# A change to a kernel

A Trainium2 kernel in Tile. Each change is traced through the code before it is run; then its result is given, and at the end why.

## The inputs

From the reference program:

~~~python
D_MODEL = 1024
BATCH = 1
SEQ = 256
DEPTH = 2
N_A_LAYERS = (DEPTH + 1) // 2
N_C_LAYERS = DEPTH // 2
D_FF = 4 * D_MODEL
EPS = 1e-6
NEG = -1e30
CONV_WIDTH = D_MODEL // 2
CONV_GROUPS = 8
CONV_K = 3
MLA_HEADS = 8
MLA_NOPE = 64
MLA_ROPE = 32
MLA_V = 64
MLA_KV_RANK = 256
MLA_Q_RANK = 3 * MLA_KV_RANK
ROPE_THETA = 10000.0
MLA_Q_BLOCK = 128
A_IN = 3 * CONV_WIDTH + MLA_Q_RANK + MLA_KV_RANK + MLA_ROPE
A_MIX = CONV_WIDTH + MLA_HEADS * MLA_V
NSA_HEADS = 16
NSA_GROUPS = 4
NSA_REP = NSA_HEADS // NSA_GROUPS
NSA_DH = 64
CMP_LEN = 32
CMP_STRIDE = 16
SLC_LEN = 64
N_SEL = 16
WINDOW = 512
NSA_Q_BLOCK = 32
FORCE_BONUS = 1e4
KV_W = NSA_GROUPS * NSA_DH
C_MIX = NSA_HEADS * NSA_DH
C_IN = C_MIX + 6 * KV_W + 3 * NSA_HEADS
CHUNK = 64
N_META = 16
PAD_FRONT = 128 - N_META
Q_BLOCK = 128
NORM_EPS = 1e-6
NEG_INF = -1e30
A_HEADS = 8
A_DIM = 64
IDX_HEADS = 8
IDX_DIM = 64
IDX_SCALE = (IDX_DIM ** -0.5) * (IDX_HEADS ** -0.5)
TOPK_MAX = 256
B_HEADS = 4
B_DK = 64
B_DV = 128
def setup_inputs(seed=0):
    out = dict(first_inputs(seed))
    for name, value in second_inputs(seed + 1).items():
        if name != "x":
            out[name + "_2"] = value
    return out
def setup_inputs(seed=0):
    import zlib
    import numpy as np
    out = dict(_drawn_inputs(seed))
    spreads = {}
    factors = {'a_q_norm': 6.515,
     'a_kv_norm': 4.178,
     'c_cmp_pe_k': 8.0,
     'rel_bias_2': 8.0,
     'norm_g_2': 3.895,
     'final_g_2': 2.878,
     'gla_gate_b_2': 5.421}
    for name, (base, spread) in spreads.items():
        noise = np.random.default_rng([zlib.crc32(name.encode()), seed]).standard_normal(out[name].shape)
        drawn = base * np.exp(spread * noise) if base else spread * noise
        out[name] = __import__('jax').numpy.asarray(drawn.astype(out[name].dtype))
    for name, factor in factors.items():
        out[name] = (out[name] * factor).astype(out[name].dtype)
    return out
~~~

## The kernel

This version passes the check below. Parts that the changes do not touch are left out, as marked.

~~~python
import math
from contextlib import ExitStack, nullcontext
import numpy as np
import concourse.bacc as _bacc
import concourse.bass as bass
import concourse.tile as _tile
from concourse import mybir
F32 = mybir.dt.float32
F32R = mybir.dt.float32r
AF = mybir.ActivationFunctionType
OP = mybir.AluOpType
AX = mybir.AxisListType
PSUM = bass.MemoryType.PSUM
D = 1024
SEQ = 256
# ... lines 16 to 19 left out
AHEAD, RAWS, PARTS = 4, 3, 8
# ... lines 21 to 36 left out
def _const_a():
    f = np.float32
    half = 16
    inv = np.power(f(10000.0), -np.arange(half, dtype=f) / f(half)).astype(f)
# ... lines 41 to 61 left out
def _const_c():
# ... lines 63 to 71 left out
    for p, hs in enumerate(_nsa_heads()):
        for gg, h in enumerate(hs):
# ... lines 74 to 118 left out
def _const_cd():
    f = np.float32
    inv = np.power(f(10000.0), -np.arange(32, dtype=f) / f(32)).astype(f)
# ... lines 122 to 142 left out
def _prep_2(o, meta, rel_bias, norm_g, final_g, w_ab, w2, gb, w_out_ab, w_cd, w_out_cd):
    o["metaT"] = np.ascontiguousarray(meta.T.reshape(8, 128, META).transpose(1, 0, 2)).reshape(128, 8 * META)
    aq, ak, av, ag, iq, ik, iw, bq, bk, bv, bg, ba = np.split(
# ... lines 146 to 150 left out
    rb = np.zeros((128, 8), np.float32)
    rb[:32] = rel_bias
    g2 = np.zeros((128, 256), np.float32)
    g2[96:112] = w2
    o["ab_s"] = np.concatenate([rb, g2, _cols(gb), _cols(norm_g[0]), _cols(norm_g[1])], 1)
    o["cab"] = _const_ab()
    cq, ck, cv, cg, dq, dk, dv, dg = np.split(w_cd, np.cumsum([256, 256, 512, 512, 512, 512, 512]).tolist(), 1)
    o["cd_in"] = _tiles(np.concatenate([dk, dq, dv, dg, ck, cq, cv, cg], 1))
    o["cd_out"] = _pairs(w_out_cd)
    o["fg"] = np.ascontiguousarray(np.broadcast_to(final_g, (128, D)))
    o["ccd"], o["cdec"] = _const_cd()
def prep(x, norm_mix_pre, norm_mix_post, norm_mlp_pre, norm_mlp_post, mlp_w1, mlp_w2, a_w_in,
# ... lines 163 to 168 left out
    o["ca"] = _const_a()
    gains = []
    for l in range(2):
        for g in (norm_mix_pre, norm_mix_post, norm_mlp_pre, norm_mlp_post):
            gains.append(_cols(g[l]))
    gains.append(_cols(a_q_norm[0]))
    gains.append(_cols(a_kv_norm[0]))
    for i in range(3):
        gains.append(_cols(a_conv_w[0, i]))
    o["gains"] = np.concatenate(gains, 1)
    w = a_w_in[0]
    wg_b, wg_c, whv, wcq, wckv, wkr = np.split(w, np.cumsum([512, 512, 512, 768, 256]).tolist(), 1)
# ... lines 181 to 211 left out
        a, b = at[1].start, at[1].stop
        h = a // self.w
        return self.tiles[h][:, a - self.w * h:b - self.w * h]
class Stream:
    def __init__(self, tc, raw, hi, lo, blocks):
        self.tc, self.nc, self.pools = tc, tc.nc, (raw, hi, lo)
        self.counts, self.halves = [], []
        for ap, w in blocks:
            n = -(-w // 1024)
# ... lines 221 to 231 stand in the diff
            self.nc.sync.dma_start(raw[:, p], ap[:, p])
            if between:
                between(i)
        with ExitStack() as c:
            for i in self.after:
                c.enter_context(self.tc.issue_after(i))
            self.count += 1
            e = self.nc.gpsimd if self.share and self.count % self.share == 0 else self.nc.vector
            for p in pieces:
                self.last = self.nc.scalar.activation(hi[:, p], raw[:, p], AF.Copy).ins
                e.tensor_tensor(lo[:, p], raw[:, p], hi[:, p].bitcast(F32), op=OP.subtract)
        self.ready.append((hi, lo))
# ... lines 244 to 248 left out
    def take(self, ahead=None):
# ... lines 250 to 252 left out
        self.fill(AHEAD if ahead is None else ahead)
        return Block([h for h, _ in b]), Block([l for _, l in b])
T_SEQ = ((0, 128), (128, 256))
T_ALL = ((0, 128), (128, 256), (144, 272))
HALVES = slice(0, 64), slice(64, 128)
class K:
    def __init__(self, ctx, tc, i, out, stop=None, dump=None):
        self.tc, self.nc, self.i, self.out, self.stop, self.dump = tc, tc.nc, i, out, stop, dump or {}
        pool = lambda n, b, **k: ctx.enter_context(tc.tile_pool(name=n, bufs=b, **k))
# ... lines 262 to 264 left out
        self.np_ = pool("norm", 2)
        self.raw, self.hi, self.lo = pool("raw", RAWS), pool("hi", PARTS), pool("lo", PARTS)
        self.dram = pool("dram", 1, space=bass.MemoryType.DRAM)
        self.pools = {"d": pool("pd", 2, space=PSUM), "m": pool("pm", 2, space=PSUM), "w": pool("pw", 4, space=PSUM)}
    def psum(self, which):
        return self.pools[which].tile([128, 512], F32, tag="p" + which, name="p" + which)
# ... lines 271 to 279 left out
    def hilo(self, hi, lo, src):
        self.nc.scalar.activation(hi, src, AF.Copy)
        self.nc.vector.tensor_tensor(lo, src, hi.bitcast(F32), op=OP.subtract)
    def start(self):
        nc, cp, i = self.nc, self.cp, self.i
        self.mhalf = cp.tile([128, 8], F32, name="mhalf")
        nc.vector.memset(self.mhalf, -0.5)
        self.gains = cp.tile([128, i["gains"].shape[1]], F32, name="gains")
        x = self.xt(SEQ, "x0")
# ... lines 289 to 292 left out
        with self.tc.tile_pool(name="warm", bufs=1) as wp:
# ... lines 294 to 309 left out
        return t[:, :8 * n].rearrange("p (k n) -> p k n", k=8)
    def xt(self, n, name):
        t = self.xp.tile([128, 8 * T2], F32, tag="x", name=name)
        return t[:, :8 * n].rearrange("p (k n) -> p k n", k=8)
    def row(self, n, tag="r", **k):
        return self.np_.tile([128, T2], F32, tag=tag, name=tag, **k)[:, :n]
    def pair(self, n, tag, **k):
        t = self.np_.tile([128, 2 * T2], F32, tag=tag, name=tag, **{"bufs": 3, **k})
        return t[:, :2 * n].rearrange("p (k n) -> p k n", k=2)
# ... lines 319 to 325 stand in the diff
    def columns(self, ps, sq, tiles, first, last):
        for k in range(sq.shape[1]):
            for j, (a, b) in enumerate(tiles):
                self.mm(ps[:, j:j + 1], sq[:, k, a:b], self.mean, first and k == 0 and j == 0,
                        last and k == sq.shape[1] - 1)
    def rows(self, row, rc, tiles):
        for j, (a, b) in enumerate(tiles):
            self.mm(row[:, a:b], rc[:, j:j + 1].broadcast_to([128, 128]), self.ident)
    def rstd(self, srcs, scale):
        ps = self.psum("m")
        for i, s in enumerate(srcs):
            self.columns(ps[:, 508:510], s, T_SEQ, i == 0, i == len(srcs) - 1)
        rc = self.power(ps[:, 508:510], scale)
        self.rows(ps, rc, T_SEQ)
        return ps[:, :SEQ]
    def square(self, x, n):
        d = self.pair(n, "sq", bufs=4)
        self.nc.scalar.activation(d, x, AF.Square)
        return d
    def total(self, sqs):
        for s in sqs[1:]:
            self.nc.gpsimd.tensor_tensor(sqs[0], sqs[0], s, op=OP.add)
        self.nc.gpsimd.tensor_tensor(sqs[0][:, 0], sqs[0][:, 0], sqs[0][:, 1], op=OP.add)
        return sqs[0][:, :1]
    def split(self, x, g, xh, xl):
        hi = self.nc.scalar.activation(xh, x, AF.Copy, scale=g).ins
        self.nc.vector.scalar_tensor_tensor(xl, x, g, xh.bitcast(F32), op0=OP.mult, op1=OP.subtract)
        return hi
    def enter(self, x, g, n):
        xh, xl = self.xg("xh", F32R, n), self.xg("xl", F32R, n)
        self.sqs, self.tiles = [], (T_SEQ if n == SEQ else T_ALL, None)
        for k in range(8):
            self.split(x[:, k], g[:, k:k + 1], xh[:, k], xl[:, k])
# ... lines 359 to 362 left out
        with self.tc.issue_after(last):
            self.sqs = [self.square(x[:, k:k + 2], n) for k in range(0, 8, 2)]
        return xh, xl
    def lead(self, two, third, hx, lx, n, outer=True):
        tiles, meta = self.tiles
        off = n - tiles[-1][1]
        ps = self.psum("m")
        sums = ps[:, 508:508 + len(tiles)]
        rc = None
        def stats(k):
            nonlocal rc
            if k == 6:
                self.columns(sums, self.total(self.sqs), tiles, True, True)
                with self.tc.high_priority():
                    rc = self.power(sums, 1.0)
        self.proj(*two, hx, lx, outer=outer, hook=stats)
        r = self.row(n)
        def rows(k):
            if k == LEADK:
                with self.tc.high_priority():
                    self.rows(ps[:, off:], rc, tiles)
                    if meta is not None:
                        self.mm(ps[:, :META], meta.broadcast_to([META, 128]), self.ident[:META, :META])
                    self.nc.scalar.activation(r, ps[:, :n], AF.Copy)
        third(rows)
        return rc, r
    def done(self, i, n, acc):
        nc = self.nc
        g, name = self.post
        if i == 0:
            self.sqs, self.sums = [], self.psum("m")
            if name:
                self.xn = self.xt(SEQ, name)
        if i % 2 == 0:
            self.sq = self.pair(SEQ, "sq", bufs=4)
        s = self.sq[:, i % 2:i % 2 + 1]
        self.last = nc.scalar.activation(s[:, 0], acc, AF.Square).ins
        self.sqs.append(s)
        add = lambda e, a, b: e.tensor_tensor(self.sqs[a], self.sqs[a], self.sqs[b], op=OP.add)
# ... lines 402 to 408 left out
        else:
            nc.scalar.activation(self.xn[:, n], acc, AF.Copy, scale=g[:, n:n + 1])
    def cross(self, x, g2, xh, xl, meta=None):
        nc, xn = self.nc, self.xn
        ps = self.sums
        self.scratch = self.psum("d")
        self.columns(ps[:, 508:510], self.sqs[6], T_SEQ, True, False)
        self.busy(BUSY[0])
        self.columns(ps[:, 508:510], self.sqs[4], T_SEQ, False, False)
        self.columns(ps[:, 508:510], self.sqs[7], T_SEQ, False, True)
        rc = self.power(ps[:, 508:510], 1.0)
        self.st.after = [self.first, self.last]
        self.st.fill(len(self.st.ready) + GAPFILL)
        self.busy(BUSY[1])
        self.rows(ps, rc, T_SEQ)
        self.busy(BUSY[2])
        row = ps[:, :SEQ]
        self.sqs, self.tiles = [], (T_SEQ, meta)
        prev = None
        def after(f, *args, **kw):
            nonlocal prev
            with self.tc.issue_after(prev) if prev is not None else nullcontext():
# ... lines 431 to 436 left out
        for k in range(8):
# ... lines 438 to 441 left out
            last = nc.scalar.activation(xh[:, k], xn[:, k], AF.Copy, scale=g2[:, k:k + 1]).ins
            after(nc.vector.scalar_tensor_tensor, xl[:, k], xn[:, k], g2[:, k:k + 1], xh[:, k].bitcast(F32),
                  op0=OP.mult, op1=OP.subtract)
            if k % 2:
                self.sqs.append(self.square(xn[:, k - 1:k + 1], SEQ))
        self.st.after = [prev, last]
# ... lines 448 to 454 left out
    def meta(self, g):
        nc = self.nc
        x4 = self.xt(T2, "x4")
# ... lines 458 to 461 left out
        t = self.pair(SEQ, "sq", bufs=4)[:, :, :8 * META].rearrange("p a (k n) -> p a k n", k=8)
        nc.vector.tensor_tensor(t[:, 0], x, g[:, :, None].broadcast_to([128, 8, META]), op=OP.mult)
        nc.scalar.activation(h, t[:, 0], AF.Copy)
        nc.vector.tensor_tensor(xl[:, :, :META], t[:, 0], h.bitcast(F32), op=OP.subtract)
        nc.scalar.activation(t[:, 1], x, AF.Square)
        ps = self.psum("m")[:META, :1]
        self.columns(ps, t[:, 1], ((0, META),), True, True)
        return x4, xh, xl, self.power(ps, 1.0)
    def banks(self):
        return [self.psum("w").rearrange("p (t n) -> p t n", t=2) for _ in range(4)]
    def acc_block(self, acc, w, ah, al, first, last):
        hi, lo = w
        for i, n in enumerate((0, 2, 4, 6, 1, 3, 5, 7) if last else range(8)):
            for k in range(2):
                s = slice((k * 8 + n) * 128, (k * 8 + n) * 128 + 128)
                self.mm3(acc[n // 2][:, n % 2], hi[:, s], lo[:, s], ah[k], al[k], first and k == 0 and n % 2 == 0,
# ... lines 478 to 485 left out
    def proj(self, outs, ws, xh, xl, kt=8, hook=None, outer=False, order=None):
        tiles = [(m, o, st, *w) for ot, w in zip(outs, ws) for m, (o, st) in enumerate(ot)]
        ks = order or range(kt)
        for k, t in [(k, t) for k in ks for t in tiles] if outer else [(k, t) for t in tiles for k in ks]:
            m, o, st, hi, lo = t
            s = slice((m * kt + k) * 128, (m * kt + k) * 128 + 128)
            self.mm3(o, hi[:, s], lo[:, s], xh(k), xl(k), st and k == ks[0], k == ks[-1])
            if hook and t is tiles[-1 if outer else 0]:
                hook(k)
    def take2(self, n, xh, xl, kt=8):
        ws = [self.st.take() for _ in range(n)]
        zs = [self.psum("d").rearrange("p (t n) -> p t n", t=2) for _ in range(n)]
        self.proj([[(z[:, 0], True), (z[:, 1], False)] for z in zs], ws,
                  lambda k: xh[:, k], lambda k: xl[:, k], kt)
        return zs
    def tiles2(self, n, xh, xl, s=slice(0, T2), banks="dd"):
        ws = [self.st.take() for _ in range(n)]
        ps = [[self.psum(b)[:, :s.stop - s.start] for b in banks[2 * i:2 * i + 2]] for i in range(n)]
        self.proj([[(p, True) for p in pp] for pp in ps], ws, lambda k: xh[:, k, s], lambda k: xl[:, k, s])
        return [p for pp in ps for p in pp]
    def mlp(self, xh, xl, before=None):
        nc = self.nc
        with self.tc.tile_pool(name="mlp", bufs=2) as mp:
            hs, res = {}, None
            def hidden(j, z, rb):
                a = mp.tile([128, 2, SEQ], F32, tag="a", name="a")
                nc.vector.scalar_tensor_tensor(a, z, 0.0, rb, op0=OP.max, op1=OP.mult)
                h = mp.tile([128, 2, SEQ], F32, tag="h", name="h")
                nc.scalar.activation(h, a, AF.Square)
                hh = mp.tile([128, 2, SEQ], F32R, tag="hh", name="hh", bufs=4)
                hl = mp.tile([128, 2, SEQ], F32R, tag="hl", name="hl", bufs=4)
                self.hilo(hh, hl, h)
                hs[j] = (hh, hl)
            zs, r = self.lead2(xh, xl)
            rb = r[:, None, :].broadcast_to([128, 2, SEQ])
            for j in range(4):
                hidden(j, zs[j], rb)
            acc = self.banks()
            for j in range(16):
                if 4 <= j + 1 < 16:
                    hidden(j + 1, self.take2(1, xh, xl)[0], rb)
# ... lines 527 to 531 left out
    def lead2(self, xh, xl, outer=True):
        zs = [self.psum(b).rearrange("p (t n) -> p t n", t=2) for b in "ddww"]
        outs = [[(z[:, 0], True), (z[:, 1], False)] for z in zs]
# ... lines 535 to 539 left out
        rc, r = self.lead((outs[:2], ws), rest, hx, lx, SEQ, outer)
        self.rc = rc
        return zs, r
    @staticmethod
    def mlp_blocks(w1, w2):
        b = [(w1[j], 2048) for j in range(4)]
        for j in range(16):
            if 4 <= j + 1 < 16:
                b.append((w1[j + 1], 2048))
            b.append((w2[j], 2048))
        return b
    def blocks_a(self):
        f = self.full
        a, q = f("a_in"), f("a_q")
        return a[:4] + f("a_kr") + a[4:6] + [(self.i["a_kv"], 2048)] + [
            b for p in range(3) for b in (q[p], a[6 + p])] + [a[9], q[3]] + f("a_out")
    def layer_a(self, xh, xl):
        nc, tc = self.nc, self.tc
        G = self.gains
# ... lines 559 to 585 stand in the diff
            kr = lp.tile([128, SEQ], F32, name="kr")
            nc.vector.tensor_tensor(kr, z, r, op=OP.mult)
            z2 = self.psum("w")[:, :SEQ]
            self.mm(z2, perm, kr)
            k1 = l2.tile([128, SEQ], F32, tag="gc", name="k1")
            nc.vector.tensor_tensor(k1, z2, ksin, op=OP.mult)
            nc.vector.tensor_tensor(kr, kr, kcos, op=OP.mult)
            nc.vector.tensor_tensor(kr, kr, k1, op=OP.add)
            held = {}
            def conv_tile(t, z):
# ... lines 596 to 600 left out
                elif kind == 1:
# ... lines 602 to 607 left out
                    nc.scalar.activation(y, u[:, 0:SEQ], AF.Copy, scale=cw[:, i:i + 1])
# ... lines 609 to 613 left out
                else:
                    y = held["y"]
                    nc.vector.tensor_tensor(y, y, z, op=OP.mult)
                    self.hilo(mh[:, i], ml[:, i], y)
# ... lines 618 to 622 left out
            conv(1)
            kt = lp.tile([128, 8, SEQ], F32, name="kt")
            qt = lp.tile([128, 8, SEQ], F32, name="qt")
            vt = lp.tile([128, 2, 512], F32, name="vt")
            hi, lo = self.st.take()
            for b in range(2):
                z = self.psum("d").rearrange("p (t n) -> p t n", t=2)
                for j in range(2):
                    m = 2 * b + j
# ... lines 632 to 639 stand in the diff
                z = self.psum("d")
                ts = slice(t * 128, t * 128 + 128)
# ... lines 642 to 648 stand in the diff
                    nc.vector.tensor_tensor(qt[:, 2 * p + e], z[:, e], tq[e], op=OP.mult)
                if p == 3:
                    acc = self.banks()
                self.mla_pair(p, qt, kt, vt, mask, mh, ml, l3, "d" if p == 3 else "w")
                if p < 3:
                    conv(2 + p)
# ... lines 655 to 660 stand in the diff
        pts = []
        for e in range(2):
            h = 2 * p + e
            s = self.psum(bank)
            self.mm(s[:, 0:128], qt[:, h, 0:128], kt[:, h, 0:128], True, False)
            self.mm(s[:, 128:384], qt[:, h, 128:256], kt[:, h], False, True)
            sm = l3.tile([128, 384], F32, tag="sm", name="sm")
            st = l3.tile([128, 4], F32, tag="st", name="st")
            for q, (a, b) in enumerate(((0, 128), (128, 384))):
                nc.vector.tensor_tensor_reduce(sm[:, a:b], s[:, a:b], mask[:, a:b], scale=1.0, scalar=3e38,
                                               op0=OP.add, op1=OP.min, accum_out=st[:, q:q + 1])
                nc.scalar.activation(sm[:, a:b], sm[:, a:b], AF.Exp, scale=-1.0, bias=st[:, q:q + 1],
                                     accum_out=st[:, 2 + q:3 + q])
            nc.vector.reciprocal(st[:, 2:4], st[:, 2:4])
            for q, (a, b) in enumerate(((0, 128), (128, 384))):
# ... lines 676 to 682 left out
            else:
                nc.scalar.activation(ps, pt[:, :384], AF.Copy)
            pts.append(ps)
        o = self.psum("m")
        for e in range(2):
            c = (2 * p + e) * 64
            self.mm(o[64 * e:64 * e + 64, 0:256], vt[:, 0, c:c + 64], pts[e][:, 0:256], True, False)
        for e in range(2):
            c = (2 * p + e) * 64
            self.mm(o[64 * e:64 * e + 64, 128:256], vt[:, 1, c:c + 64], pts[e][:, 256:384], False, True)
        self.hilo(mh[:, 4 + p], ml[:, 4 + p], o[:, :256])
# ... lines 694 to 697 left out
    def layer_c(self, xh, xl):
        nc, tc = self.nc, self.tc
        with tc.tile_pool(name="lc", bufs=1) as lp, tc.tile_pool(name="lc2", bufs=2) as l2:
            tile = lambda shape, name: lp.tile(shape, F32, name=name)
            w1 = [l2.tile([128, 1024], F32, tag="q2", name=f"w1{a}", bufs=3) for a in range(2)]
# ... lines 703 to 707 left out
            qt = self.xt(SEQ, "qt")
            kh = lp.tile([128, 2, 2, 512], F32R, name="kh")
            kl = lp.tile([128, 2, 512], F32R, name="kl")
            vt, gt, rq = tile([128, 2, 512], "vt"), tile([128, 2, 3, 16], "gt"), tile([128, SEQ], "rq")
            kbd, vbd = tile([128, 2, 32], "kbd"), tile([128, 2, 2, 64], "vbd")
            pct = tile([128, 2, 2, 128], "pct")
            zs, r = self.lead2(xh, xl)
            rc, rb = self.rc, r[:, None, :].broadcast_to([128, 2, SEQ])
            nc.vector.tensor_scalar(rq, r, -0.125, None, op0=OP.mult)
            blk = self.nsa_blocks(zs[:2], rb, cw, lp)
            for gp in range(2):
                k = l2.tile([128, 512], F32, tag="pm1", name="kcat", bufs=3)
                kcat = k.rearrange("p (kt b n) -> p kt b n", kt=2, b=2)
                for b in range(2):
                    nc.vector.tensor_tensor(kcat[:, :, b], zs[2 + b][:, gp].rearrange("p (kt n) -> p kt n", kt=2),
                                            r.rearrange("p (kt n) -> p kt n", kt=2), op=OP.mult)
                for gg, h in enumerate(HALVES):
                    nc.scalar.activation(kh[h, gp, gg], k[h], AF.Copy)
                    nc.vector.tensor_tensor(kl[h, gp], k[h], kh[h, gp, gg].bitcast(F32), op=OP.subtract)
                    nc.scalar.activation(kh[HALVES[1 - gg], gp, gg], k[h], AF.Copy)
            q2, pts = {}, {}
            def queries(j):
                q = qt[:, 2 * j:2 * j + 2]
                nc.vector.tensor_tensor(q, self.take2(1, xh, xl)[0], rq[:, None, :].broadcast_to([128, 2, SEQ]), op=OP.mult)
                q2[j] = l2.tile([128, 2, 2, SEQ], F32R, tag="q2", name="q2", bufs=3)
                for gg, h in enumerate(HALVES):
                    nc.scalar.activation(q2[j][h, gg], q[h], AF.Copy)
                    nc.vector.tensor_tensor(q2[j][HALVES[1 - gg], gg], q[h], q2[j][h, gg].bitcast(F32),
                                            op=OP.subtract)
            def values():
                zv = [self.psum("d"), self.psum("d")]
                for hf in range(2):
                    hi, lo = self.st.take()
                    for k in range(4):
                        s = slice(512 * k, 512 * k + 512)
                        for t in range(2):
                            ts = slice(128 * t, 128 * t + 128)
                            kk = 4 * hf + k
                            self.mm3(zv[t], xh[:, kk, ts], xl[:, kk, ts], hi[:, s], lo[:, s], kk == 0, kk == 7)
                for t in range(2):
                    nc.scalar.activation(vt[:, t], zv[t], AF.Copy, scale=rc[:, t:t + 1])
            def scores(p, bank="w"):
                pts[p] = self.nsa_scores(p, q2[p // 2][:, :, p % 2], kh, kl, gt, l2, bank)
            out = lambda p: self.nsa_out(p, pts.pop(p), vt, vbd, pct, mh, ml)
            cmp = lambda ps, gp: self.nsa_cmp(ps, gp, qt, kbd, cs, gt, pct, l2)
            queries(0)
            self.nsa_gates(xh, xl, r, cs[:, 512:514], gt, lp)
            scores(0)
            self.nsa_compress(self.psum("d"), blk, w1, cw, cs[:, 514:516], kbd, vbd, lp)
            mh = lp.tile([128, 8, SEQ], F32R, tag="mh", name="mh")
            ml = lp.tile([128, 8, SEQ], F32R, tag="ml", name="ml")
# ... lines 759 to 777 left out
    def nsa_gates(self, xh, xl, r, has, gt, lp):
# ... lines 779 to 781 left out
        ge = lp.tile([48, SEQ], F32, name="ge")
        nc.vector.tensor_tensor(ge, z[0:48], r[0:48], op=OP.mult)
        nc.scalar.activation(ge, ge, AF.Exp, scale=-1.0)
# ... lines 785 to 792 left out
    def nsa_blocks(self, zs, rb, cw, lp):
        nc = self.nc
        blk = []
        for a, z in enumerate(zs):
            t = lp.tile([128, 2048], F32, tag="mh" if a == 0 else "ml", name=f"zz{a}")
# ... lines 798 to 800 left out
            for gg, s in enumerate(HALVES):
                nc.vector.tensor_tensor(zg[0:64, :, gg, :], z[s], rb[s], op=OP.mult)
            nc.scalar.activation(zz[64:128, :, 0:255], zz[0:64, :, 1:256], AF.Copy)
            zv = zz.rearrange("p g (n s) -> p s g n", s=16)
            pe = cw[:, 16 * a:16 * a + 16]
            for hf in range(2):
                for g in range(4):
                    nc.gpsimd.tensor_tensor(
                        b[:, 8 * hf:8 * hf + 8, g], zv[:, 0:16:2, g, hf:hf + 15],
                        pe[:, 8 * hf:8 * hf + 8, None].broadcast_to([128, 8, 15]), op=OP.add)
            blk.append(b)
        return blk
    def nsa_compress(self, ps, blk, w1, cw, half, kbd, vbd, lp):
# ... lines 814 to 819 left out
        u = lp.tile([128, 60], F32, name="u")
        e = lp.tile([128, 60], F32, name="e")
        hd = lp.tile([128, 4, 16], F32, name="hd")
# ... lines 823 to 828 left out
        nc.scalar.activation(e, e, AF.Tanh, scale=math.sqrt(2.0 / math.pi))
# ... lines 830 to 837 left out
        for gg, s in enumerate(HALVES):
            nc.vector.tensor_copy(kbd[s, :, 16 * gg:16 * gg + 16], kp[s].rearrange("p (gp n) -> p gp n", gp=2))
        hr = lp.tile([128, 2, 4, 32], F32, name="hr")
        nc.vector.tensor_copy(
            hr[64:128], hg[64:128].rearrange("p gp gg n -> p gp (gg n)")[:, :, None, :].broadcast_to([64, 2, 4, 32]))
# ... lines 843 to 847 left out
    def nsa_cmp(self, ps, gp, qt, kbd, cs, gt, pct, l2):
# ... lines 849 to 854 left out
        sm = l2.tile([128, 16, 16], F32, tag="scm", name="scm", bufs=1)
        sf = sm.rearrange("p a b -> p (a b)")
        st = l2.tile([128, 2, 16], F32, tag="st1", name="st1")
        nc.vector.tensor_tensor(sf, s, cs[:, 256 * gp:256 * gp + 256], op=OP.add)
        nc.vector.tensor_reduce(st[:, 0], sm, axis=AX.X, op=OP.min)
        nc.vector.tensor_tensor(sm, sm, st[:, 0, :, None].broadcast_to([128, 16, 16]), op=OP.subtract)
        nc.scalar.activation(sf, sf, AF.Exp, scale=-1.0)
# ... lines 862 to 865 left out
        nc.vector.tensor_tensor(sm, sm, st[:, 1, :, None].broadcast_to([128, 16, 16]), op=OP.mult)
# ... lines 867 to 870 left out
    def nsa_scores(self, p, q2, kh, kl, gt, l2, bank):
# ... lines 872 to 876 left out
        for gg in range(2):
            st = l2.tile([128, 2, 2, 2], F32, tag=f"st{gg}", name=f"st{gg}")
            h = HALVES[gg]
            pm = []
            for t in range(2):
# ... lines 882 to 885 left out
                s = s.rearrange("p (kt b n) -> p b kt n", b=2, n=128)
                pt = l2.tile([128, 2, t + 1, 128], F32, tag=f"pm{t}", name=f"pm{t}", bufs=3)
                pm.append(pt)
                bias = (cb[:, gg, 0:128] if t == 0 else cb[:, gg, 128:384]).rearrange("p (kt n) -> p kt n", n=128)
                for b in range(2):
                    o = pt[:, b]
                    nc.vector.tensor_tensor_reduce(o, s[:, b], bias, scale=1.0, scalar=3e38, op0=OP.add, op1=OP.min,
                                                   accum_out=st[:, 0, t, b:b + 1])
                    nc.scalar.activation(o, o, AF.Exp, scale=-1.0, bias=st[:, 0, t, b:b + 1],
# ... lines 895 to 902 left out
            for b in range(2):
                tp = self.psum("m")
                for j, src in enumerate((pm[0][:, b, 0], pm[1][:, b, 0], pm[1][:, b, 1])):
# ... lines 906 to 909 left out
                else:
                    nc.scalar.activation(d, tp[:, :384], AF.Copy)
                pts[gg, b] = d
        return pts
    def nsa_out(self, p, pts, vt, vbd, pct, mh, ml):
# ... lines 915 to 918 left out
        for b in range(2):
            for kt in range(2):
                for gg in range(2):
                    c = 256 * b + 64 * (2 * gp + gg)
                    qs = slice(0, 256) if kt == 0 else slice(128, 256)
                    src = pts[gg, b][:, 0:256] if kt == 0 else pts[gg, b][:, 256:384]
                    self.mm(o[64 * gg:64 * gg + 64, qs], vt[:, kt, c:c + 64], src, False, b == 1 and kt == 1)
        self.hilo(mh[:, p], ml[:, p], o)
    def by_token(self, dst, tiles):
        nc = self.nc
        n = len(tiles)
        for t, (a, b) in enumerate(((0, 16), (16, 144), (144, 272))):
# ... lines 931 to 949 left out
        ps = self.psum("w")[0:8, :400]
# ... lines 951 to 961 left out
    def layer_ab(self, xh, xl, x, g):
        nc, tc = self.nc, self.tc
        with tc.tile_pool(name="ab", bufs=1) as lp, tc.tile_pool(name="ab2", bufs=2) as l2:
# ... lines 965 to 1000 left out
                kdj = l2.tile([128, T2], F32, tag="rl", name="kd")
# ... lines 1002 to 1017 left out
            with tc.tile_pool(name="dsa", bufs=2) as dp:
# ... lines 1019 to 1061 left out
    def decays(self, nz, eb, en, ed, gp):
# ... lines 1063 to 1066 left out
        one = tile([128, 1], "one")
# ... lines 1068 to 1081 left out
        nc.scalar.activation(eb, bc, AF.Exp, scale=1.0 / 16)
        nc.scalar.activation(en, bc, AF.Exp, scale=-1.0 / 16)
# ... lines 1084 to 1091 left out
        nc.scalar.activation(ed, ed, AF.Exp, scale=1.0 / 16)
        nc.scalar.activation(dec, dec, AF.Exp, scale=1.0 / 16)
        return dec
    def select(self, nz, ps, r, mk, iq, gp, l2):
# ... lines 1096 to 1107 left out
        for t, sc in enumerate(mk):
            wd = sc.shape[1]
            for h in range(8):
# ... lines 1111 to 1113 left out
                rl = l2.tile([128, T2], F32, tag="rl", name="rl")[:, :wd]
# ... lines 1115 to 1128 left out
        st = gp.tile([128, 4, 128], F32, tag="gst", name="gst", bufs=1)
# ... lines 1130 to 1207 left out
        nc.scalar.activation(sm, sm, AF.Exp, scale=-1.0)
# ... lines 1209 to 1217 left out
    def dsa_scores(self, pr, aq, ak, skew, mk, dp, bank):
# ... lines 1219 to 1221 left out
        for g in range(2):
# ... lines 1223 to 1226 left out
            st = dp.tile([128, 4], F32, tag="st", name="st", bufs=4)
            bs = []
            for t, wd in ((0, 144), (1, 272)):
# ... lines 1230 to 1232 left out
                bs.append(b)
                nc.gpsimd.tensor_tensor(b, tt[:, T2 - wd:], mk[t], op=OP.add)
                nc.vector.tensor_tensor_reduce(b, s, b, scale=1.0, scalar=3e38, op0=OP.add, op1=OP.min,
                                               accum_out=st[:, t:t + 1])
                nc.scalar.activation(b, b, AF.Exp, scale=-1.0, bias=st[:, t:t + 1], accum_out=st[:, 2 + t:3 + t])
            nc.vector.reciprocal(st[:, 2:4], st[:, 2:4])
            for t, b in enumerate(bs):
                rc = st[:, 2 + t:3 + t]
                nc.vector.tensor_scalar(pmeta[:, t, g], b[:, 0:16], rc, None, op0=OP.mult)
                nc.vector.tensor_scalar(b[:, 16:], b[:, 16:], rc, None, op0=OP.mult)
            p = self.psum("m")
            for j, src in enumerate((bs[0][:, 16:144], bs[1][:, 16:144], bs[1][:, 144:272])):
# ... lines 1245 to 1248 left out
            else:
                nc.scalar.activation(pt, p[:, :384], AF.Copy)
            pts.append(pt)
# ... lines 1252 to 1255 left out
        nc.scalar.activation(pmt, p[0:32, :256], AF.Copy)
# ... lines 1257 to 1271 left out
    def layer_cd(self, xh, xl, x):
# ... lines 1273 to 1275 left out
        with tc.tile_pool(name="cd", bufs=1) as lp, tc.tile_pool(name="cd2", bufs=2) as l2, \
                tc.tile_pool(name="cd4", bufs=4) as l4:
            tile = lambda shape, name: lp.tile(shape, F32, name=name)
# ... lines 1279 to 1286 left out
            mkb, idb = lp.tile([128, 128], BF, name="mkb"), lp.tile([128, 128], BF, name="idb")
# ... lines 1288 to 1308 left out
            for j in range(4):
                f = l2.tile([128, T2], F32, tag=f"vf{j % 2}", name=f"dk{j}")
                nc.vector.tensor_tensor(f, ps[j], r, op=OP.mult)
                dk.append(f)
# ... lines 1313 to 1315 left out
            for j in range(4):
# ... lines 1317 to 1323 left out
                else:
                    nc.scalar.activation(dkr[:, j], p, AF.Copy)
            for b in range(2):
                for j, p in enumerate(self.tiles2(1, xh, xl, S) if b else pdq):
                    nc.vector.tensor_tensor(dq[:, 2 * b + j], p, rk[:, S], op=OP.mult)
            xtok = self.xp.tile([128, 8 * T2], F32, tag="x", name="xtok")[:, :2 * D].rearrange("p (t d) -> p t d", t=2)
            for t in range(2):
                for hf in range(2):
# ... lines 1332 to 1335 left out
                    nc.scalar.activation(xtok[:, t, 512 * hf:512 * hf + 512], p, AF.Copy)
            mix = self.xt(SEQ, "mix2")
            dvt = self.values(xh, xl, r, l2, l2, "dvt")
            for t in range(2):
                p = self.psum("w")
                self.mm(p, anti, dvt[:, 1 + t])
                nc.scalar.activation(dvr[:, t], p, AF.Copy)
# ... lines 1343 to 1348 left out
            def silu(dst):
                for j, p in enumerate(self.tiles2(1, xh, xl, S)):
# ... lines 1351 to 1356 left out
            for dst, rr, s in ((ck, rk, slice(0, T2)), (cq, r, S)):
                for j, q in enumerate(self.tiles2(1, xh, xl, s)):
                    n = s.stop - s.start
                    z = l2.tile([128, T2], F32, tag="sz", name="rz")[:, :n]
                    nc.vector.tensor_tensor(z, q, rr[:, s], op=OP.mult)
# ... lines 1362 to 1390 left out
            for k in range(8):
                self.hilo(mh[:, k], ml[:, k], mix[:, k])
            self.finish(xtok, mh, ml, fg, tile)
    def stick_head(self, h, dq, dkr, idb, mkb, es, zero, wts, l2, l4):
# ... lines 1395 to 1400 left out
        for t, n in ((0, 144), (1, 272)):
# ... lines 1402 to 1406 left out
            nc.scalar.activation(om, z, AF.Sigmoid, scale=-1.0)
            nc.scalar.activation(b, z, AF.Sigmoid)
            e = es[(2 * h + t) % 4]
            nc.vector.tensor_tensor_scan(e[:, 1:n], om[:, 0:n - 1], zero.broadcast_to([128, n - 1]), initial=1.0,
# ... lines 1411 to 1413 left out
            ws.append(b)
        p = self.psum("m")
        for j, src in enumerate((ws[0][:, 0:128], ws[1][:, 128:256], ws[1][:, 0:128])):
# ... lines 1417 to 1420 left out
        else:
            nc.scalar.activation(w, p[:, :384], AF.Copy)
# ... lines 1423 to 1440 left out
    def retention(self, h, ck, cq, cvt, dect, mix, rp):
# ... lines 1442 to 1462 left out
        st = rp.tile([128, 4], F32, tag="rst", name="rst")
        jk = rp.tile([128, 128], F32, tag="rjk", name="rjk")
        for t in range(2):
            nc.scalar.activation(ob[:, t], o[:, 128 * t:128 * t + 128], AF.Copy, accum_out=st[:, t:t + 1])
# ... lines 1467 to 1470 left out
        rs = self.power(st[:, 2:4], 1.0 / 128)
# ... lines 1472 to 1477 left out
    def finish(self, xt, mh, ml, fg, tile):
# ... lines 1479 to 1481 left out
        for b in range(4):
            hi, lo = self.st.take()
            for t in range(2):
                ts = slice(128 * t, 128 * t + 128)
                for p, c, d in zip(acc[t], cuts[t], cuts[t][1:]):
                    for k in range(2):
                        s = slice(k * D + c, k * D + d)
                        kk = 2 * b + k
                        self.mm3(p, mh[:, kk, ts], ml[:, kk, ts], hi[:, s], lo[:, s], kk == 0, kk == 7)
        st = tile([128, 2, 4], "fst")
        junk = self.pair(SEQ, "sq", bufs=4).rearrange("p k n -> p (k n)")
        rs = []
        for t in range(2):
            n = len(cuts[t]) - 1
            for i, (c, d) in enumerate(zip(cuts[t], cuts[t][1:])):
                y, p = xt[:, t, c:d], acc[t][i]
                add = nc.vector.tensor_tensor(y, y, p, op=OP.add).ins
                sq = nc.scalar.activation(junk[:, :d - c], y, AF.Square, accum_out=st[:, t, i:i + 1]).ins
            with self.tc.issue_after(add):
# ... lines 1501 to 1507 stand in the diff
            with self.tc.issue_after(ts) if t else nullcontext():
                e.tensor_tensor(xt[:, t, h:h + 512], xt[:, t, h:h + 512], fg[:, h:h + 512], op=OP.mult)
        for t in range(2):
            o = self.out[128 * t:128 * t + 128]
            h = 512 * t
            z, y = xt[:, t, h:h + 512], xt[:, t, 512 - h:1024 - h]
            with self.tc.issue_after(ts if t else add), self.tc.issue_after(sq):
                nc.vector.scalar_tensor_tensor(y, y, rs[t], fg[:, 512 - h:1024 - h], op0=OP.mult, op1=OP.mult)
                nc.scalar.activation(z, z, AF.Copy, scale=rs[t])
            nc.sync.dma_start(o[:, 512 - h:1024 - h], y)
            nc.scalar.dma_start(o[:, h:h + 512], z)
    def full(self, name):
        a = self.i[name]
        return [(a[b], a.shape[2]) for b in range(a.shape[0])]
    def run(self):
        nc, i = self.nc, self.i
        blocks = self.blocks_a() + self.mlp_blocks(i["w1_0"], i["w2_0"]) + self.blocks_c() + self.mlp_blocks(
# ... lines 1525 to 1531 stand in the diff
        for j in range(4):
            self.post = (gain(4 * (j // 2) + 1 + 2 * (j % 2)), f"x{j + 1}" if j < 3 else None)
            if j == 0:
                self.layer_a(xh, xl)
            elif j == 1:
                self.mlp(xh, xl)
            elif j == 2:
                self.st.share = SHARE
                self.layer_c(xh, xl)
                self.st.share = 0
# ... lines 1542 to 1555 left out
    def second(self, x, xh, xl):
        with self.tc.tile_pool(name="ag", bufs=1) as self.agp:
# ... lines 1558 to 1572 left out
~~~

## The check

Each version is built for the chip and then run in the instruction-level simulator with its race detector on. The run must end, and the outputs must be finite and agree with the reference within bounds. A version can fail by a data race, a semaphore race, a deadlock, NaN or inf, wrong values, a read of memory that it has not written, or a refusal by the build. The simulator fills memory that was never written with NaN and refuses most reads of bytes that still belong to an earlier tile. Tile gives a tile its slot at its first write; tiles of one tag take their slots in the order in which the code first writes them, while other ready work may be reordered; a deadlock over slots is found when the kernel is built. The race detector takes semaphore waits and drains, with what follows from them, as order. Queue order serves between TensorE's matmuls and transposes, except in the row-tile case below; on another engine it does not order a compute instruction's write after an earlier compute instruction's read, whatever the distance. It also counts as data races, when nothing orders them, two engines on one PSUM bank and 32-partition quadrant, reads included; two matmuls from different row tiles of one tiling mode into one bank and quadrant; and two Pool instructions in which different Q7 cores both read or both write the same 16 partitions, the cores being counted from each operand's start partition. A wait on an engine's compute instruction covers its earlier compute instructions. Most reads of SBUF or PSUM bytes last written under another tensor's name are refused, padding included.

## Change 1, to the kernel above

~~~diff
--- before.py
+++ after.py
@@ -221,11 +221,13 @@
             self.counts.append(n)
             self.halves += [(ap[:, w // n * h:w // n * (h + 1)], w // n) for h in range(n)]
         self.ready, self.after = [], []
-        self.count, self.share = 0, 0
+        self.count, self.share, self.extra = 0, 0, None
     def _emit(self, cuts=None, between=None):
         ap, w = self.halves.pop(0)
-        tile = lambda n, dt: self.pools[n].tile([128, 1024], dt, tag=f"st{n}", name=f"st{n}")[:, :w]
-        raw, hi, lo = tile(0, F32), tile(1, F32R), tile(2, F32R)
+        tile = lambda pool, n, dt: pool.tile([128, 1024], dt, tag=f"st{n}", name=f"st{n}")[:, :w]
+        one = self.extra is not None and self.count % (RAWS + 1) == RAWS
+        raw = tile(self.extra if one else self.pools[0], 0, F32)
+        hi, lo = tile(self.pools[1], 1, F32R), tile(self.pools[2], 2, F32R)
         cuts = cuts or (0, w)
         pieces = [slice(a, b) for a, b in zip(cuts, cuts[1:])]
         for i, p in enumerate(pieces):
@@ -319,7 +321,7 @@
     def power(self, ms, scale):
         nc = self.nc
         p, n = ms.shape
-        r = self.np_.tile([128, 8], F32, tag="rc", name="rc", bufs=4)[:p, :n]
+        r = self.np_.tile([128, 8], F32, tag="rc", name="rc", bufs=6)[:p, :n]
         self.first = nc.vector.tensor_scalar(r, ms, scale, EPS, op0=OP.mult, op1=OP.add).ins
         nc.gpsimd.tensor_tensor(r, r, self.mhalf[:p, :n], op=OP.pow)
         return r
@@ -559,27 +561,39 @@
         g_q, g_kv, cw = G[:, 64:70], G[:, 70:72], G[:, 72:84]
         with tc.tile_pool(name="la", bufs=1) as lp, tc.tile_pool(name="la2", bufs=2) as l2, \
                 tc.tile_pool(name="la3", bufs=3) as l3:
+            self.st.extra = lp
             ca = lp.tile([128, 4 * SEQ + 384 + 128], F32, name="ca")
             tq = [ca[:, 0:256], ca[:, 256:512]]
             kcos, ksin, mask, perm = ca[:, 512:768], ca[:, 768:1024], ca[:, 1024:1408], ca[:, 1408:1536]
-            cr = self.xt(SEQ, "cr")
             mh = lp.tile([128, 8, SEQ], F32R, name="mh")
             ml = lp.tile([128, 8, SEQ], F32R, name="ml")
             nh = lp.tile([128, 8, SEQ], F32R, name="nh")
             nl = lp.tile([128, 8, SEQ], F32R, name="nl")
             zs, r = self.lead2(xh, xl, outer=False)
-            nc.sync.dma_start(ca, self.i["ca"])
-            rb = r[:, None, :].broadcast_to([128, 2, SEQ])
-            for j in range(4):
-                nc.vector.tensor_tensor(cr[:, 2 * j:2 * j + 2], zs[j], rb, op=OP.mult)
-            def latent(s, e, g, div):
-                rr = self.rstd([self.square(cr[:, k:k + 2], SEQ) for k in range(s, e, 2)], 1024.0 / div)
-                for k in range(s, e):
-                    nc.vector.scalar_tensor_tensor(cr[:, k], cr[:, k], g[:, k - s:k - s + 1], rr,
-                                                   op0=OP.mult, op1=OP.mult)
-                    self.hilo(nh[:, k], nl[:, k], cr[:, k])
-            latent(0, 2, g_kv, 256)
-            latent(2, 8, g_q, 768)
+            rc2 = self.np_.tile([128, 8], F32, name="rc2", bufs=1)[:, :2]
+            nc.gpsimd.tensor_tensor(rc2, self.rc, self.rc, op=OP.mult)
+            sqs = []
+            for k in range(8):
+                z = zs[k // 2][:, k % 2]
+                g = g_kv[:, k:k + 1] if k < 2 else g_q[:, k - 2:k - 1]
+                self.split(z, g, nh[:, k], nl[:, k])
+                if k % 2:
+                    sqs.append(self.square(zs[k // 2], SEQ))
+            def latent(sqs, scale):
+                ps = self.psum("m")
+                self.columns(ps[:, 508:510], self.total(sqs), T_SEQ, True, True)
+                ms = self.np_.tile([128, 8], F32, tag="ms", name="ms", bufs=2)[:, :2]
+                nc.vector.scalar_tensor_tensor(ms, ps[:, 508:510], scale, rc2, op0=OP.mult, op1=OP.mult)
+                rl = self.power(ms, 1.0)
+                nc.gpsimd.tensor_tensor(rl, rl, self.rc, op=OP.mult)
+                self.rows(ps, rl, T_SEQ)
+                return rl, ps[:, :SEQ]
+            rc_kv, r_kv = latent(sqs[:1], 1024.0 / 256)
+            rr = lp.tile([128, SEQ], F32, name="rr")
+            nc.scalar.activation(rr, r_kv, AF.Copy)
+            r_q = latent(sqs[1:], 1024.0 / 768)[1]
+            for t in tq:
+                nc.vector.tensor_tensor(t, t, r_q, op=OP.mult)
             w = self.st.take()
             z = self.psum("d")[:, :SEQ]
             self.proj([[(z, True)]], [w], lambda k: xh[:, k], lambda k: xl[:, k])
@@ -632,8 +646,9 @@
                     for k in range(2):
                         s = slice((2 * m + k) * 128, (2 * m + k) * 128 + 128)
                         self.mm3(z[:, j], hi[:, s], lo[:, s], nh[:, k], nl[:, k], k == 0 and j == 0, k == 1)
-                nc.vector.tensor_copy(kt[0:64, 4 * b:4 * b + 4:2], z[0:64])
-                nc.scalar.activation(kt[64:128, 4 * b + 1:4 * b + 4:2], z[64:128], AF.Copy)
+                for e, h in enumerate(HALVES):
+                    nc.vector.tensor_tensor(kt[h, 4 * b + e:4 * b + 4:2], z[h], rr[h, None, :].broadcast_to([64, 2, SEQ]),
+                                            op=OP.mult)
             nc.scalar.activation(kt[64:128, 0::2], kr[64:128, None, :].broadcast_to([64, 4, SEQ]), AF.Copy)
             nc.vector.tensor_copy(kt[0:64, 1::2], kr[0:64, None, :].broadcast_to([64, 4, SEQ]))
             for t in range(2):
@@ -642,7 +657,7 @@
                 for k in range(2):
                     s = slice(1024 + k * 512, 1024 + k * 512 + 512)
                     self.mm3(z, nh[:, k, ts], nl[:, k, ts], hi[:, s], lo[:, s], k == 0, k == 1)
-                nc.scalar.activation(vt[:, t], z, AF.Copy)
+                nc.scalar.activation(vt[:, t], z, AF.Copy, scale=rc_kv[:, t:t + 1])
             for p in range(4):
                 z = self.take2(1, nh[:, 2:8], nl[:, 2:8], 6)[0]
                 for e in range(2):
@@ -655,6 +670,7 @@
                 if p == 2:
                     conv(5)
             self.show("mixh", mh.bitcast(F32))
+            self.st.extra = None
             self.out_proj(mh, ml, acc)
     def mla_pair(self, p, qt, kt, vt, mask, mh, ml, l3, bank):
         nc = self.nc
@@ -1501,7 +1517,7 @@
                 nc.vector.tensor_scalar(st[:, t, 3:4], st[:, t, 0:1], st[:, t, 1:2], D * EPS, op0=OP.add, op1=OP.add)
                 if n == 3:
                     ts = nc.vector.tensor_tensor(st[:, t, 3:4], st[:, t, 3:4], st[:, t, 2:3], op=OP.add).ins
-            r = self.np_.tile([128, 8], F32, tag="rc", name="rc", bufs=4)[:, :1]
+            r = self.np_.tile([128, 8], F32, tag="rc", name="rc", bufs=6)[:, :1]
             nc.gpsimd.tensor_tensor(r, st[:, t, 3:4], self.mhalf[:, :1], op=OP.pow)
             rs.append(r)
             e, h = (nc.gpsimd, 0) if t == 0 else (nc.vector, 512)
@@ -1525,7 +1541,7 @@
             i["w1_1"], i["w2_1"]) + self.blocks_ab() + self.blocks_cd()
         self.st = Stream(self.tc, self.raw, self.hi, self.lo, blocks)
         x = self.start()
-        nc.scalar.activation(self.np_.tile([128, 8], F32, tag="rc", name="rc", bufs=4), self.mhalf, AF.Exp)
+        nc.scalar.activation(self.np_.tile([128, 8], F32, tag="rc", name="rc", bufs=6), self.mhalf, AF.Exp)
         gain = lambda j: self.gains[:, 8 * j:8 * j + 8]
         xh, xl = self.enter(x, gain(0), SEQ)
         g_ab = self.ab_s[:, 266:274]
~~~

### Trace

1. Hunks in order.
 - `Stream`: adds `extra`. In `_emit`, a half with `self.count % (RAWS + 1) == RAWS` takes its raw tile, tag `st0`, from `self.extra` when that is set.
 - `power`, `finish`, `run`: tag `rc` goes from 4 to 6 buffers of 32 bytes.
 - `layer_a` head: sets `self.st.extra = lp`. It drops `cr`, the line `nc.sync.dma_start(ca, self.i["ca"])`, the four `cr` products and the old `latent`. It adds `rc2`, splits straight from `zs`, a new `latent` (tag `ms`), `rr` and an in-place scaling of `tq`.
 - `kt`: two Vector products with `rr` replace a copy on Vector and a copy on ScalarE.
 - `vt`: gains `scale=rc_kv[:, t:t + 1]`.
 - End of `layer_a`: `self.st.extra = None` before `out_proj`.

2. Raw rotation. `RAWS` is 3, so counts 3, 7, 11 and so on use the `lp` slot, and counts 0, 1, 2, 4, 5, 6 the old pool. `self.count += 1` runs once per `_emit`, after the choice is made. With `lp` at bufs=1, the half of count 11 reuses the slot of count 7. The DMA into it needs the ScalarE copy and the Vector or Pool subtraction of count 7 to be finished, and those wait on nothing newer than a hi/lo slot. Tile derives that release. Clearing `extra` precedes the pool's exit, so no later half asks a closed pool.

3. Does `self.rc` exist when `rc2` reads it? `lead2` ends with `self.rc = rc`, and `rc` comes from `power(sums, 1.0)` over two columns, so [128, 2]. `rc2` is cut to `[:, :2]`. All operands are SBUF, which Pool may read. The extra `rc` buffers leave room for `self.rc`, `rc_kv` and the q result together. This place holds.

4. Splits. For k = 0, `z = zs[0][:, 0]` with `g_kv[:, 0:1]`; for k = 1, `g_kv[:, 1:2]`; for k = 2, `g_q[:, 0:1]`; for k = 7, `g_q[:, 5:6]`. `split` has ScalarE read the PSUM tile and write `nh`. Vector then reads the same PSUM tile plus SBUF `xh`, which is one PSUM tensor input, as the Trainium skill's PSUM page allows. ScalarE and Vector sharing a bank would collide without order, but Vector reads `xh`, so it waits for its ScalarE half. The next ScalarE read of that bank is serialized by Tile's bank tracking. `square(zs[k // 2], SEQ)` writes a [128, 2, 256] pair, four in all on tag `sq` with bufs=4.

5. New `latent`. `sqs[:1]` has one entry, so `total` adds only its two halves. `sqs[1:]` has three. `columns` writes two columns at 508:510 and closes the group. `ms` is mean × scale × rc², and `power` gives the inverse root with EPS, which equals the old norm of the scaled latent. Multiplying by `self.rc` restores the first norm's factor. `rows` then writes columns 0:256 of the same bank after `ms` has read 508:510, through the chain `ms`, `rl`, matmul. The algebra agrees: `nh` carries z·g only, and the factor is put back in `kt` by `rr`, in `vt` by `rc_kv`, and in q through `tq`. Output `qt` is `z[:, e]` times `tq[e]`, so scaling `tq` by `r_q` is the intended fold.

6. `kt` shapes: for e = 0, rows 0:64 and heads 4b, 4b+2; for e = 1, rows 64:128 and heads 4b+1, 4b+3. `z[h]` is [64, 2, 256] and `rr[h, None, :]` broadcasts to it. The old halves covered the same places.

7. Who writes `ca`? It is a fresh tile: `ca = lp.tile([128, 4 * SEQ + 384 + 128], F32, name="ca")`, 1536 floats, 6 KiB per partition. Its views are `tq` (0:512), `kcos` (512:768), `ksin` (768:1024), `mask` (1024:1408) and `perm` (1408:1536). In the old code the one writer was the `dma_start` after `lead2`. The new text goes from `lead2` straight to `rc2`, and no added line brings the DMA back. Could another place load it? The head of `layer_a` from `g_q` to the `kr` projection stands wholly in the hunk, with no gap. `ca` is local, and `lead2` receives only `xh`, `xl` and `outer`, so its unprinted lines cannot reach this tile. `self.i["ca"]` is merely the DRAM input. The `ca` name appears in no added line.

8. First touch of `ca`. Program order gives `for t in tq: nc.vector.tensor_tensor(t, t, r_q, op=OP.mult)`. On the first trip it reads `ca[:, 0:256]` and writes the same bytes; the second does 256:512. This multiply is the tile's first write, so its slot is given here, and its input is whatever was in the slot. Then `self.mm(z2, perm, kr)` reads 1408:1536, and `ksin`, `kcos` and later `mask` in `mla_pair` are read with no write at all. The unprinted conv lines lie after the `tq` read, so nothing in them can have filled `ca` beforehand.

9. What do the bytes hold? The `warm` pool opened and closed in `start` before this pool, so bytes of `la` may still belong to an earlier tile; those the simulator refuses. If they were never written, they hold NaN and the multiply reads memory no one wrote. In either case the read itself is of undefined contents, ahead of any output comparison. Only if the NaN were let through would it surface as a NaN result.

10. Space. `lp` gains 4 KiB for `st0`, 1 KiB for `rr` and a few small tiles, while `cr` came from a shared tag and frees nothing certain. The total cannot be formed from the printed lines, so a refusal for space stays a side risk.

11. Weighing. The rotation, the algebra and the PSUM order all close. The dropped load of `ca` is certain on every schedule and, in the traced order, is met at the first `tq` multiply. The forecast is a read of memory never written, or still an earlier tile's; NaN is the second choice.

Verdict before the run: it reads memory that it has not written, or goes out of bounds (chance of passing: 3 in 100).

### Result

The version read memory that it had not written, or went out of bounds.

~~~text
RuntimeError: Attempt to read data for sbuf tensor ca_187 (id: 31) accessed memory that's uninitialized
~~~

## Trying a fix

Steps 7 and 8 of the trace found this fault: the refused tensor `ca_187` is the tile `ca`, whose only writer, `nc.sync.dma_start(ca, self.i["ca"])`, the change dropped. A repair has to supply that load before the `tq` products; its old place after `lead2` serves.

~~~diff
--- before.py
+++ after.py
@@ -571,4 +571,5 @@
             nl = lp.tile([128, 8, SEQ], F32R, name="nl")
             zs, r = self.lead2(xh, xl, outer=False)
+            nc.sync.dma_start(ca, self.i["ca"])
             rc2 = self.np_.tile([128, 8], F32, name="rc2", bufs=1)[:, :2]
             nc.gpsimd.tensor_tensor(rc2, self.rc, self.rc, op=OP.mult)
~~~

The load writes all 1536 columns of `ca` before the `tq` products, and Tile makes each reader wait for it, so `tq`, `kcos`, `ksin`, `mask` and `perm` hold data. No new space is asked for, and the build already got through allocation. What remains is a second fault hidden behind the first, in the `rc` or `sq` slots, the raw rotation or the values; the algebra of step 5 holds, so a pass is likely. Chance of passing: 85 in 100.

The patched version passed the check.

The run confirms that the restored load closes the uninitialized read and that the whole version agrees with the reference in the simulator; the patched version was not run on a chip. The patch cures the fault and gives up no part of the change, since the load stands after `lead2` as before. By the printed code, another place between the tile's creation and the `tq` loop would also put the write before the first read; no other place was run. No run tested the other hunks alone.

## Why change 1 failed

The deciding rule is that most reads of bytes never written are refused, as the message shows for `ca` here; it comes from the stated check. Before the change, the load after `lead2` protected every view of the tile, and Tile made each reader wait for it. The added in-place product is one reader that may have been refused, though the message names no instruction.

A chip would be harmed too (not run): by the code, rotation, mask and permutation would come from whatever bytes SBUF held, so the results would be meaningless.

The trace in hindsight. The forecast was right, by the right cause; steps 7 and 8 decided it. Recounted: 4 × 256 + 384 + 128 = 1536 floats, 6 KiB per partition; the view bounds agree. One detail is false: step 10 gives `lp` a few small tiles, but `rc2` and `ms` come from `self.np_`, so `lp` gains only `st0` and `rr`.

Step 9 left open whether the bytes were unwritten or an earlier tile's; the message says uninitialized. Step 10's doubt about space is settled: the failing version was built and ran up to the read, and the patched version passed. That pass bears out the raw rotation, splits, `latent` and `kt` together in the simulator, none of them alone. Step 2's release of the raw slot, which waits on hi/lo slots, rested partly on left-out lines. Its list of counts that use the `lp` slot holds only while `extra` is set, and left-out lines decide which counts fall in that time.

To carry over. When a change rewrites a block, list each removed write, loads by `dma_start` included. For the bytes of it that are still read, find the line that now writes them before their first read, above all where a new in-place operation becomes the tile's first access.
